# A change to a kernel

A Trainium2 kernel in raw Bass. Each change is traced through the code before it is run; then its result is given, and at the end why.

## The inputs

From the reference program:

~~~python
D_MODEL = 1024
BATCH = 1
SEQ = 256
DEPTH = 2
HEAD_DIM = 64
N_HEADS = D_MODEL // HEAD_DIM
SB_HEADS = N_HEADS // 4
DIL_HEADS = N_HEADS - SB_HEADS
DIL_PATTERNS = ((128, 1), (512, 4), (2048, 16))
DIL_GROUP_HEADS = DIL_HEADS // len(DIL_PATTERNS)
OUT_WIDTH = (SB_HEADS + DIL_GROUP_HEADS) * HEAD_DIM
BLOCK = 128
N_BUCKETS = 32
MAX_DISTANCE = 2048
D_FF = 2816
RWKV_HEAD = 64
RWKV_HEADS = D_MODEL // RWKV_HEAD
D_DECAY_LORA = 64
D_AAA_LORA = 64
D_GATE_LORA = 160
NORM_EPS = 1e-6
GN_EPS = 64e-5
NEG_INF = -1e30
N_EVEN = (DEPTH + 1) // 2
N_ODD = DEPTH // 2
GRID_W = 64
CTX_LEN = 256
Q_BLOCK = 128
ROPE_THETA = 10000.0
EPS = 1e-6
N_MOD = 6
N_BRANCH = 3
CONV_DIM = 512
CONV_WIDTH = 31
MLA_HEADS = 8
MLA_Q_RANK = 384
MLA_KV_RANK = 256
MLA_NOPE = 64
MLA_ROPE = 32
MLA_V = 64
MLA_QK = MLA_NOPE + MLA_ROPE
GQA_HEADS = 8
GQA_KV_HEADS = 2
GQA_HEAD_DIM = 64
GQA_GROUP = GQA_HEADS // GQA_KV_HEADS
FFN_CONV_WIDTH = 3
MLA_SCALE = MLA_QK ** -0.5
def setup_inputs(seed=0):
    out = dict(first_inputs(seed))
    for name, value in second_inputs(seed + 1).items():
        if name != "x":
            out[name + "_2"] = value
    return out
def setup_inputs(seed=0):
    import zlib
    import numpy as np
    out = dict(_drawn_inputs(seed))
    spreads = {}
    factors = {'attn_q_norm': 7.578,
     'attn_k_norm': 7.41,
     'rw_w1': 8.0,
     'rw_w2': 8.0,
     'rw_a1': 3.104,
     'rw_a2': 3.08,
     'rw_kk': 5.546,
     'rw_lnx_g': 2.925,
     'rw_lnx_b': 8.0,
     'ctx_2': 4.494,
     'b_mod_2': 5.698,
     'g_norm1_2': 8.0,
     'g_norm2_2': 3.517,
     'b_gate_2': 8.0,
     'conv_dw_b_2': 8.0,
     'conv_ln_g_2': 8.0,
     'conv_ln_b_2': 8.0,
     'g_q_a_2': 8.0,
     'w_q_b_2': 3.815,
     'g_kv_a_2': 8.0,
     'g_mla_q_2': 8.0,
     'g_mla_k_2': 8.0,
     'g_gqa_q_2': 8.0,
     'g_gqa_k_2': 8.0,
     'ffn_dw_b_2': 8.0}
    for name, (base, spread) in spreads.items():
        noise = np.random.default_rng([zlib.crc32(name.encode()), seed]).standard_normal(out[name].shape)
        drawn = base * np.exp(spread * noise) if base else spread * noise
        out[name] = __import__('jax').numpy.asarray(drawn.astype(out[name].dtype))
    for name, factor in factors.items():
        out[name] = (out[name] * factor).astype(out[name].dtype)
    return out
~~~

## The kernel

This version passes the check below. Parts that the changes do not touch are left out, as marked.

~~~python
from contextlib import ExitStack
import concourse.bass as bass
import concourse.mybir as mybir
import numpy as np
F32 = mybir.dt.float32
BF16 = mybir.dt.bfloat16
ALU = mybir.AluOpType
ACT = mybir.ActivationFunctionType
AX_X = mybir.AxisListType.X
P = 128
D = 1024
KT = D // P
S = 256
NT = S // P
HD = 64
# ... lines 16 to 24 left out
CONV, TAPS = 512, 31
QR, KVR = 384, 256
MH, NOPE, ROPE, QK = 8, 64, 32, 96
# ... lines 28 to 39 stand in the diff
VCOL = {}
NV = 0
for _name, _n in VECTORS:
    VCOL[_name] = NV
# ... lines 44 to 62 left out
def constants():
# ... lines 64 to 80 left out
    put("levels_t", np.concatenate([m.T for m in levels[1:]], 1))
    above = (i[:, None] < i[None]).astype(np.float32)
    keep = np.concatenate([above, np.ones((P, P), np.float32), above], 1)
    sb = np.concatenate([keep, np.where(keep > 0, 0, NEG), (i[:, None] >= i[None])], 1).astype(np.float32)
# ... lines 85 to 94 left out
def rope_constants():
    def tables(dim):
# ... lines 97 to 101 left out
        ang = np.concatenate([ang_r, ang_r, ang_c, ang_c], -1).T
# ... lines 103 to 118 left out
class Link:
    def __init__(self, eng, sem):
        self.eng, self.sem, self.n, self.loop = eng, sem, 0, 0
    def mark(self, ins):
        ins.then_inc(self.sem, 1)
        self.n += 1
    def wait(self):
        self.eng.wait_ge(self.sem, self.loop + self.n)
# ... lines 127 to 129 left out
class Weights:
# ... lines 131 to 133 left out
    def take(self, blocks=1):
        t, b = divmod(self.n, BLOCKS)
        if b == 0:
            self.pe.wait_ge(self.loaded[t % RING], 16 * (t // RING + 1))
            self.pending = t > 0
        self.n += blocks
        return self.ring[:, t % RING, b * P:(b + blocks) * P]
    def used(self, mm):
        if self.pending:
            mm.then_inc(self.freed, 1)
            self.pending = False
    def skip(self):
        self.n += -self.n % BLOCKS
def build(nc, d, out):
    tiles = d["weights"].shape[0]
    ctx = ExitStack()
    with ctx:
        def sb(name, cols, dt=F32, parts=P):
            return ctx.enter_context(nc.sbuf_tensor(name, [parts, cols], dt))
        def sem(name):
            return ctx.enter_context(nc.semaphore(name))
# ... lines 155 to 157 left out
        vec = sb("vec", NV)
# ... lines 159 to 163 left out
        ps = ctx.enter_context(nc.psum_tensor("ps", [P, 8, 512], F32))
        scratch = nc.dram_tensor("toeplitz_rows", [DIL_HEADS, 384], F32, kind="Internal")
        def V(name, i=0):
            return vec[:, VCOL[name] + i:VCOL[name] + i + 1]
        def C(name, n=P):
            return const[:, CCOL[name]:CCOL[name] + n]
        def carve(at, *shape, parts=P):
            n = int(np.prod(shape))
            v = arena[0:parts, at:at + n]
            if len(shape) == 2:
                v = v.rearrange("p (a b) -> p a b", a=shape[0])
            if len(shape) == 3:
                v = v.rearrange("p (a b c) -> p a b c", a=shape[0], b=shape[1])
            return v
# ... lines 178 to 204 left out
        rw_v = carve(12288, NT, D)
        b_tok, k_tok = carve(14336, D), carve(15360, D)
# ... lines 207 to 220 left out
        Aak, Arb, Ark = [[carve(24576 + 2048 * i + 512 * b, 4, P) for b in range(NB)] for i in range(3)]
        Am = [rstd[:, i, :].rearrange("p (n t) -> p n t", n=4) for i in range(2)]
        Xs = carve(16384, 2, 512)
# ... lines 224 to 233 stand in the diff
        rden = carve(10676, 2, 2)
        rope = carve(10800, ROPE_COLS)
        rot_m, rot_g = rope[0:QK, 0:QK], rope[:, P:2 * P]
# ... lines 237 to 257 left out
        STREAMS = [dict(i=0, x=cx, cond=1, layer=0, slot=0, rope=False, full=True, ready="c_ready", need=0),
                   dict(i=1, x=x[:], cond=0, layer=0, slot=S, rope=True, full=True, ready="x_ready", need=6),
                   dict(i=2, x=cx, cond=1, layer=1, slot=0, rope=False, full=False, ready="c_ready", need=2),
                   dict(i=3, x=x[:], cond=0, layer=1, slot=S, rope=True, full=True, ready="x_ready", need=8)]
        NORMS = {0: 6, 1: 8, 2: 10, 3: 11}
        FULL = {0: 0, 1: 1, 3: 2}
        HEADS = MH + GH
        MM_STREAM, MM_KEYS = 45, 10
        NORM_OF_FFN = {4: 8, 5: 10, 6: 13}
        loaded = [sem(f"tile_loaded{i}") for i in range(RING)]
        NAMES = """freed const_loaded x_loaded zero_set pe_step act_step dve_step pool_step
            sq_ready ss_ready std_ready h_ready x_ready gate_ready up_ready gate_used act_ready down_done
            mm_ready mm_evac proj_ready bias_in bias_mm bias_row bias_out bias_ready flip_ready flip_used
            v_ready v_evac qk_sq qk_ss qk_std qk_normed sb_z sb_abs sb_log sb_sp sb_cum sb_arg sb_w sb_o merged_ready
# ... lines 272 to 278 stand in the diff
        block = ctx.enter_context(nc.Block())
        @block.sync
        def _(sp):
            sp.dma_start(x[:], d["x"].rearrange("p (k t) -> p k t", k=KT)).then_inc(s["x_loaded"], 16)
            sp.dma_start(const[:], d["const"]).then_inc(s["const_loaded"], 16)
            sp.dma_start(vec[:], d["vec"]).then_inc(s["const_loaded"], 16)
# ... lines 285 to 287 left out
            with sp.Fori(1, rounds) as r:
                for t in range(RING):
                    sp.wait_ge(s["freed"], (r - 1) * RING + t + 1)
                    sp.dma_start(ring[:, t, :], d["weights"][bass.ds(r * RING + t, 1)].rearrange("a p n -> (a p) n"))\
# ... lines 292 to 295 left out
            sp.wait_ge(s["x_ready"], 10)
# ... lines 297 to 299 left out
        def _(pool):
# ... lines 301 to 303 left out
            pool.dma_start(sbc, d["sbc"]).then_inc(s["bias_in"], 16)
            nc.gpsimd.memset(zero_row[:], 0.0).then_inc(s["zero_set"], 1)
            pool.wait_ge(s["bias_row"], 1)
# ... lines 307 to 312 stand in the diff
                        if b < 2:
                            pool.wait_ge(s["inv_T"], 28 * c + 4 * l + b + 3)
                        else:
                            pool.wait_ge(s["inv_B"], 24 * c + 4 * l + b - 1)
                        at = CCOL["levels_t"] + l * P
                        mask = const[:, at:at + P].unsqueeze(1).broadcast_to((P, 4, P))
                        nc.gpsimd.tensor_tensor(Am[b % 2], At[b], mask, ALU.mult).then_inc(s["am_ready"], 1)
            pool.wait_ge(s["x_ready"], 5)
            pool.dma_start(cx.rearrange("p k t -> p (k t)"), d["ctx"]).then_inc(s["ctx_in"], 16)
            pool.dma_start(rope, d["rope"]).then_inc(s["ctx_in"], 16)
        @block.tensor
        def _(pe):
# ... lines 325 to 331 left out
            def pairs(count, kt, rhs):
                for p in range(count):
                    if mm_n[0] >= 4:
                        pe.wait_ge(s["mm_evac"], mm_n[0] - 3)
                    for m in range(2):
                        for k in range(kt):
                            mm = pe.matmul(ps[:, mm_n[0] % 4, m * S:(m + 1) * S], w.take(), rhs(k),
                                           start=(k == 0), stop=(k == kt - 1))
                            w.used(mm)
                    mm.then_inc(s["mm_ready"], 1)
                    mm_n[0] += 1
            def project_out(kt, rhs):
                for p in range(4):
                    for m in range(2):
                        for k in range(kt):
                            mm = pe.matmul(ps[:, p, m * S:(m + 1) * S], w.take(), rhs(k), start=(k == 0), stop=(k == kt - 1))
                            w.used(mm)
                    mm.then_inc(s["proj_ready"], 1)
            def ffn(n, h_need):
                base, t0 = n * FPAIRS, w.n // BLOCKS
                pe.wait_ge(s["h_ready"], h_need)
                pe.wait_ge(s["zero_set"], 1)
                for bank in range(4, 8):
                    pe.matmul(ps[:, bank, :], zero_row[:, 0:P], zero_row[:], start=True, stop=False, skip_group_check=True)
                def arrived(t, i):
                    pe.wait_ge(loaded[t % RING], 16 * i + 16 * (t // RING + 1))
                def project(t, i, bank, opening=False):
                    arrived(t, i)
                    for m in range(2):
                        for k in range(KT):
                            b = m * KT + k
                            mm = pe.matmul(ps[:, bank, m * S:(m + 1) * S], ring[:, t % RING, b * P:(b + 1) * P], h[:, k, :],
                                           start=(k == 0), stop=(k == KT - 1))
                            if b == 0 and not opening:
                                mm.then_inc(s["freed"], 1)
                    return mm
                def down(t, i, buf, j, last=False):
                    pe.wait_ge(s["act_ready"], base + j + 1)
                    arrived(t, i)
                    for r in range(2):
                        for m in range(KT):
                            b = r * KT + m
                            mm = pe.matmul(ps[:, 4 + m // 2, (m % 2) * S:(m % 2 + 1) * S],
                                           ring[:, t % RING, b * P:(b + 1) * P], act[:, buf, r, :],
                                           start=False, stop=last and r == 1, skip_group_check=True)
                            if b == 0:
                                mm.then_inc(s["freed"], 1)
                    mm.then_inc(s["down_done"], 1)
                project(t0, 0, 0, opening=(t0 == 0)).then_inc(s["gate_ready"], 1)
                project(t0 + 1, 0, 1).then_inc(s["up_ready"], 1)
                with pe.Fori(0, (FPAIRS - 1) // 2) as i:
                    for half in range(2):
                        t, j = t0 + 2 + 3 * half, 2 * i + half
                        bank = 2 * ((half + 1) % 2)
                        pe.wait_ge(s["gate_used"], base + j)
                        pe.wait_ge(s["act_ready"], base + j)
                        project(t, i, bank).then_inc(s["gate_ready"], 1)
                        project(t + 1, i, bank + 1).then_inc(s["up_ready"], 1)
                        down(t + 2, i, half, j)
                down(t0 + 3 * FPAIRS - 1, 0, 0, FPAIRS - 1, last=True)
                w.n += 3 * FPAIRS * BLOCKS
# ... lines 393 to 395 left out
            def attention(h_need):
                pe.wait_ge(s["h_ready"], h_need)
                pairs(8, KT, lambda k: h[:, k, :])
                for g in range(2):
                    for k in range(KT):
                        wv = w.take(4)
                        for t in range(NT):
                            mm = pe.matmul(ps[:, 4 + 2 * g + t, :], h[:, k, t * P:(t + 1) * P], wv,
                                           start=(k == 0), stop=(k == KT - 1))
                            w.used(mm)
# ... lines 406 to 474 left out
            def rwkv(h_need):
# ... lines 476 to 487 left out
                def widen(rows, i):
                    pe.wait_ge(s["mm_evac"], mm0 + i + 1)
                    for p in range(4):
                        pe.wait_ge(s["mm_evac"], mm_n[0] - 3)
                        for m in range(2):
                            for k, n in enumerate(rows):
                                mm = pe.matmul(ps[:, mm_n[0] % 4, m * S:(m + 1) * S], w.take()[0:n, :], lora[0:n, i + k, :],
                                               start=(k == 0), stop=(k == len(rows) - 1))
                                w.used(mm)
# ... lines 497 to 528 left out
                rows = [slice(0, HD), slice(HD, P)]
                for c in range(NT):
                    for b in range(NB):
                        n = 3 * (NB * c + b)
                        for i, src in enumerate((rw_b, rw_k)):
# ... lines 534 to 537 left out
                            for p, (m, half) in enumerate(heads[b]):
                                mm = pe.matmul(ps[:, 2 * i + p // 2, (p % 2) * S:(p % 2 + 1) * S], src[rows[half], m, c * P:(c + 1) * P],
                                               AR[rows[half], m, c].rearrange("p w t -> p (w t)"), start=True, stop=True)
# ... lines 541 to 545 left out
                        for p, (m, half) in enumerate(heads[b]):
                            mm = pe.matmul(ps[:, 4, p * P:(p + 1) * P], AR[rows[half], m, c, 0], rw_b[rows[half], m, c * P:(c + 1) * P],
# ... lines 548 to 569 left out
                    for b, p, m, half in where:
                        o, v = ps[:, half, m * HD:(m + 1) * HD], rw_v[:, c, m * P + half * HD:m * P + (half + 1) * HD]
                        mm = pe.matmul(o, Aak[b][:, p], v, start=True, stop=(c == 0))
                        if c:
                            mm = pe.matmul(o, AR[rows[half], m, c, 0], S0[rows[half], m, :], start=False, stop=True)
# ... lines 575 to 581 left out
                    for b, p, m, half in where:
                        o, v = ps[rows[half], 4 + 2 * half + m // 4, (m % 4) * P:(m % 4 + 1) * P], rw_v[:, c, m * P + half * HD:m * P + (half + 1) * HD]
                        pe.matmul(o, Us[:, half, m * HD:(m + 1) * HD], Arb[b][:, p], start=True, stop=False)
                        mm = pe.matmul(o, v, Ark[b][:, p], start=False, stop=(c == 0))
                        if c:
                            mm = pe.matmul(o, S0[rows[half], m, :], AR[rows[half], m, c, 1], start=False, stop=True)
                    mm.then_inc(s["rw_y"], 1)
                    if c == 0:
                        for b, p, m, half in where:
                            f = slice(m * P + half * HD, m * P + (half + 1) * HD)
                            o = ps[rows[half], 2 + half, m * HD:(m + 1) * HD]
# ... lines 593 to 596 left out
                head_sums(y, 0, "gn_sum")
                pe.wait_ge(s["gn_sq"], 1)
                head_sums(xx, 4, "gn_ss")
# ... lines 600 to 614 stand in the diff
                    for k in range(kt):
                        mm = pe.matmul(ps[rows, mm_n[0] % 4, m * S:(m + 1) * S], w.take()[:, 0:rows.stop - rows.start], rhs(k),
                                       start=(k == 0), stop=(k == kt - 1))
                        w.used(mm)
                mm.then_inc(s["mm_ready"], 1)
                mm_n[0] += 1
            def stream(t):
# ... lines 622 to 635 left out
                wv = [w.take() for _ in range(KT)]
                for tt in range(NT):
                    for k in range(KT):
                        mm = pe.matmul(ps[:, mm_n[0] % 4, tt * S:tt * S + P], h[:, k, tt * P:(tt + 1) * P], wv[k],
                                       start=(k == 0), stop=(k == KT - 1))
                        w.used(mm)
# ... lines 642 to 645 left out
                pe.wait_ge(s["in_sq"], i + 1)
# ... lines 647 to 653 left out
                pe.matmul(ps[:, 7, 0:S], C("head_ones"), sq_g[:, 4, :], start=True, stop=True).then_inc(s["in_ss"], 1)
                if full:
                    pairs(12, KT, hk)
                pe.wait_ge(s["in_normed"], i + 1)
# ... lines 658 to 660 left out
                for p in range(MH // 2):
                    pe.wait_ge(s["mm_evac"], mm_n[0] - 3)
                    wk = [w.take() for _ in range(2)]
                    for half in range(2):
                        for k in range(2):
                            mm = pe.matmul(ps[0:HD, mm_n[0] % 4, half * S:(half + 1) * S], wk[k][:, half * HD:(half + 1) * HD], kva[:, k, :],
                                           start=(k == 0), stop=(k == 1))
                            w.used(mm)
# ... lines 669 to 671 left out
                for k in range(2):
                    wv = w.take(4)
                    for tt in range(NT):
                        mm = pe.matmul(ps[:, (mm_n[0] + tt) % 4, :], kva[:, k, tt * P:(tt + 1) * P], wv, start=(k == 0), stop=(k == 1))
                        w.used(mm)
# ... lines 677 to 679 left out
                if full:
                    n = FULL[i]
                    for src, bank, need, ready in ((conv, 4, "glu_in", "glu_sum"), (sq, 5, "glu_sq", "glu_ss")):
# ... lines 683 to 746 left out
                pe.wait_ge(s["glu_out"], n + 1)
# ... lines 748 to 755 left out
                ffn(4 + n, NORMS[i] + 2)
# ... lines 757 to 759 left out
            ffn(0, 1)
# ... lines 761 to 763 left out
            ffn(1, 3)
            norm(3)
            ffn(2, 4)
            norm(4)
# ... lines 768 to 774 stand in the diff
                    pe.wait_ge(s[left[t["i"]][0]], left[t["i"]][1])
                norm(NORMS[t["i"]])
                stream(t)
        @block.scalar
        def _(actv):
# ... lines 780 to 782 left out
            def norm(n, src, need):
# ... lines 784 to 786 left out
                a(std[:, 0, 0:S], ps[:, 4, 0:S], ACT.Sqrt, bias=NORM_EPS, scale=1.0 / D).then_inc(s["std_ready"], 1)
            def ffn(n):
                base = n * FPAIRS
                def step(j, buf, first=False):
                    actv.wait_ge(s["gate_ready"], base + j + 1)
                    if not first:
                        actv.wait_ge(s["act_ready"], base + j - 1)
                    a(silu_g[:, buf, :], ps[:, 2 * buf, :], ACT.Silu).then_inc(s["gate_used"], 1)
                step(0, 0, True)
                step(1, 1, True)
                with actv.Fori(1, (FPAIRS - 1) // 2) as i:
                    for half in range(2):
                        step(2 * i + half, half)
                step(FPAIRS - 1, 0)
# ... lines 801 to 805 left out
            def attention():
# ... lines 807 to 820 left out
                def take_biases(banks):
                    for b in banks:
                        actv.wait_ge(s["flip_ready"], b + 1)
                        rows = ps[:, 1 + b % 3, :].rearrange("p (n w) -> p n w", n=2)
                        a(bias[:, 2 * b:2 * b + 2, P:SBW], rows, ACT.Copy)
                        a(bias[:, 2 * b:2 * b + 2, 0:P], rows[:, :, P:S], ACT.Copy).then_inc(s["flip_used"], 1)
# ... lines 827 to 836 left out
            def rwkv():
                mm0 = mm_n[0]
                def evac(dst, func, bias=0.0, last=True, rows=P, m=None):
                    actv.wait_ge(s["mm_ready"], mm_n[0] + 1)
                    src = ps[0:rows, mm_n[0] % 4, :]
                    src = src.rearrange("p (m t) -> p m t", m=2) if m is None else src[:, m * S:(m + 1) * S]
# ... lines 843 to 846 left out
                evac(lora[0:64, 0, :], ACT.Tanh, rows=64, m=0)
                evac(lora[0:64, 1, :], ACT.Copy, rows=64, m=0)
                evac(lora[:, 2, :], ACT.Sigmoid, m=0, last=False)
                evac(lora[0:32, 3, :], ACT.Sigmoid, rows=32, m=1)
# ... lines 851 to 877 left out
            def conv_ffn(n):
                base, at = n * FPAIRS, (n - 4) * FPAIRS
                def step(j, buf, first=False):
                    if not first:
                        actv.wait_ge(s["conv_done"], 4 * (at + j - 1))
                    else:
                        actv.wait_ge(s["h_ready"], NORM_OF_FFN[n])
                    for side, (need, done) in enumerate((("gate_ready", "gate_used"), ("up_ready", "up_used"))):
# ... lines 886 to 889 left out
                    actv.wait_ge(s["conv_done"], 4 * (at + j) + 4)
                    if not first:
                        actv.wait_ge(s["act_ready"], base + j - 1)
                    a(silu_g[:, buf, :], tc[buf][:, 0:2, :].rearrange("p m t -> p (m t)"), ACT.Silu).then_inc(s["silu_ready"], 1)
# ... lines 894 to 899 left out
            def stream(t):
                i, full, slot, l = t["i"], t["full"], t["slot"], t["layer"]
                def evac(dst, func=ACT.Copy, bias=0.0, last=True, rows=slice(0, P), cols=slice(0, 512), fold=2):
                    actv.wait_ge(s["mm_ready"], mm_n[0] + 1)
                    src = ps[rows, mm_n[0] % 4, cols]
# ... lines 905 to 915 left out
                a(k_m[NOPE:QK, :, slot:slot + S], ps[NOPE:QK, mm_n[0] % 4, S:2 * S].unsqueeze(1).broadcast_to((ROPE, MH, S)), ACT.Copy)                    .then_inc(s["mm_evac"], 1)
# ... lines 917 to 929 left out
                actv.wait_ge(s["in_ss"], i + 1)
# ... lines 931 to 935 left out
                root(stds[:, 6, :], ps[:, 7, 0:S], HD).then_inc(s["in_std"], 1)
                if full:
                    for m in range(24):
                        evac(gates[:, m, :], ACT.Sigmoid, bias=V("b_gate", 24 * l + m), cols=slice((m % 2) * S, (m % 2 + 1) * S), fold=0,
                             last=m % 2 == 1)
                    for p in range(MH // 2):
                        evac(q_m[0:QK, 2 * p:2 * p + 2, :], rows=slice(0, QK))
                for p in range(MH // 2):
                    evac(k_m[0:NOPE, 2 * p:2 * p + 2, slot:slot + S], rows=slice(0, NOPE))
                for tt in range(NT):
                    evac(v_m[:, slot // P + tt, :], fold=0)
                if full:
                    n = FULL[i]
                    actv.wait_ge(s["glu_ss"], n + 1)
                    root(std[:, 0, 0:S], ps[:, 5, 0:S], CONV).then_inc(s["glu_std"], 1)
                    actv.wait_ge(s["glu_norm"], n + 1)
                    for k in range(4):
                        ins = a(conv[:, k, :], conv[:, k, :], ACT.Silu, bias=V("conv_ln_b", 4 * l + k))
                    ins.then_inc(s["glu_out"], 1)
# ... lines 955 to 976 left out
            actv.wait_ge(s["const_loaded"], 32)
            norm(0, x[:], (s["x_loaded"], 16))
            ffn(0)
# ... lines 980 to 985 stand in the diff
            norm(4, x[:], (s["x_ready"], 4))
# ... lines 987 to 995 stand in the diff
                norm(NORMS[t["i"]], t["x"], (s[t["ready"]], t["need"]) if t["need"] else (s["ctx_in"], 32))
                stream(t)
        @block.vector
        def _(dve):
            link = Link(dve, s["dve_step"])
            tt, ts, stt = nc.vector.tensor_tensor, nc.vector.tensor_scalar, nc.vector.scalar_tensor_tensor
            def norm(n, src, gain):
                dve.wait_ge(s["std_ready"], n + 1)
                link(nc.vector.reciprocal(rstd[:, 0, 0:S], std[:, 0, 0:S]))
# ... lines 1005 to 1012 stand in the diff
                    if not first:
                        dve.wait_ge(s["down_done"], base + j - 1)
                    tt(act[:, buf].rearrange("p r t -> p (r t)"), ps[:, 2 * buf + 1, :], silu_g[:, buf, :], ALU.mult)\
                        .then_inc(s["act_ready"], 1)
                step(0, 0, True)
                step(1, 1, True)
# ... lines 1019 to 1024 stand in the diff
                    xb = x[:, 2 * b:2 * b + 2, :].rearrange("p m t -> p (m t)")
                    ins = stt(out=xb, in0=ps[:, 4 + b, :], scalar=0.5, in1=xb, op0=ALU.mult, op1=ALU.add)
                ins.then_inc(s["x_ready"], 1)
            def add_projection(n):
                for p in range(4):
                    dve.wait_ge(s["proj_ready"], 4 * n + p + 1)
                    xb = x[:, 2 * p:2 * p + 2, :].rearrange("p m t -> p (m t)")
                    ins = tt(xb, xb, ps[:, p, :], ALU.add)
                ins.then_inc(s["x_ready"], 1)
            def distance_bias():
                dve.wait_ge(s["bias_mm"], 1)
                dve.wait_ge(s["bias_in"], 64)
                tt(drow[:, 0:TOEP], ps[0:DIL_HEADS, 7, 0:TOEP], dmask, ALU.add).then_inc(s["bias_row"], 1)
            def attention(mm0):
# ... lines 1039 to 1052 left out
                for i in range(SB_HEADS):
                    link.mark(stt(out=z_neg[:, i, :], in0=ps[:, i, 0:SBW], scalar=SCALE, in1=neg, op0=ALU.mult, op1=ALU.add))
                dve.wait_ge(s["sb_log"], 1)
                link.wait()
                link(tt(flat(z_sp), flat(z_sp), flat(z_log), ALU.add))
# ... lines 1058 to 1073 left out
                for j in range(GROUP):
                    L, b = logit[:, j % 2], 1 + 3 * (j % 2)
                    dve.wait_ge(s["dl_s"], j + 1)
                    link(stt(out=L, in0=ps[:, b:b + 3, 0:SBW], scalar=SCALE, in1=bias[:, 3 * j:3 * j + 3, :],
                             op0=ALU.mult, op1=ALU.add))
# ... lines 1079 to 1093 left out
            def rwkv(mm0):
# ... lines 1095 to 1099 left out
                def mix(i, which):
                    for k in range(KT):
                        ins = stt(out=mixed[i % 2][:, k, :], in0=xx[:, k, :], scalar=V("rw_mix", which * KT + k), in1=h[:, k, :],
                                  op0=ALU.mult, op1=ALU.add)
# ... lines 1104 to 1110 left out
                for m in range(KT):
                    for c in range(NT):
                        link.mark(nc.vector.tensor_tensor_scan(cum[:, NT * m + c, 1:P + 1], C("ones"), rw_b[:, m, c * P:(c + 1) * P], 0.0,
                                                               ALU.mult, ALU.add))
                link.wait()
                link(nc.vector.tensor_copy(mid.unsqueeze(2), cum[:, :, P // 2:P // 2 + 1]))
                tt(cum, cum, mid.unsqueeze(2).broadcast_to((P, 2 * KT, P + 1)), ALU.subtract).then_inc(s["rw_pow"], 1)
                ts(one_less, vec[:, VCOL["k_a"]:VCOL["k_a"] + KT], -1.0, 1.0, ALU.mult, ALU.add)
# ... lines 1119 to 1169 left out
                rows = [slice(0, HD), slice(HD, P)]
                for c in range(NT):
                    for b in range(NB):
# ... lines 1173 to 1186 left out
                        tt(Tt[b], Tt[b], wide("ident"), ALU.add).then_inc(s["inv_T"], 1)
                    with dve.Fori(0, 6) as l:
                        for b in range(NB):
# ... lines 1190 to 1192 left out
                            tt(rf, rf, ps[:, 5 + 2 * (b % 2), :], ALU.add).then_inc(s["inv_T"], 1)
# ... lines 1194 to 1242 left out
            def conv_ffn(n, t):
                base, at, l = n * FPAIRS, (n - 4) * FPAIRS, t["layer"]
                xb, cond = t["x"], t["cond"]
# ... lines 1246 to 1248 left out
                def step(j, buf, first=False):
                    dve.wait_ge(s["gate_used"], base + j + 1)
                    dve.wait_ge(s["up_used"], at + j + 1)
                    for tap in range(3):
                        for q in range(4):
# ... lines 1254 to 1258 left out
                            dve.wait_ge(link.sem, link.loop + link.n - 3 + (0 if tap == 1 else q))
# ... lines 1260 to 1263 left out
                            else:
                                ins.then_inc(s["conv_done"], 1)
                    dve.wait_ge(s["silu_ready"], at + j + 1)
                    dve.wait_ge(s["conv_done"], 4 * (at + j) + 4)
# ... lines 1268 to 1286 left out
            def stream(t, mm):
# ... lines 1288 to 1296 left out
                tt(sq_g[:, 4, :], key, key, ALU.mult).then_inc(s["in_sq"], 1)
                dve.wait_ge(s["in_std"], i + 1)
# ... lines 1299 to 1310 left out
                scale(key, V("g_gqa_k", l), stds[:, 6, :]).then_inc(s["in_normed"], 1)
                if full:
# ... lines 1313 to 1318 left out
                    for tap in range(TAPS):
                        for b in range(4):
                            wt = V("conv_w", (TAPS * l + tap) * 4 + b)
                            src = glu[:, b, tap:tap + S]
                            if tap == 0:
                                link.mark(ts(conv[:, b, :], src, wt, V("conv_b", 4 * l + b), ALU.mult, ALU.add))
                                continue
                            dve.wait_ge(link.sem, link.n - 3)
                            link.mark(stt(out=conv[:, b, :], in0=src, scalar=wt, in1=conv[:, b, :], op0=ALU.mult, op1=ALU.add))
                    link.wait()
                    nc.vector.memset(nmax, 0.0).then_inc(s["glu_in"], 1)
                    dve.wait_ge(s["glu_sum"], n + 1)
                    for b in range(4):
                        link.mark(stt(out=conv[:, b, :], in0=ps[:, 4, 0:S], scalar=-1.0 / CONV, in1=conv[:, b, :], op0=ALU.mult, op1=ALU.add))
                    link.wait()
                    tt(flat(sq[:, 0:4, :]), flat(conv), flat(conv), ALU.mult).then_inc(s["glu_sq"], 1)
                    dve.wait_ge(s["glu_std"], n + 1)
# ... lines 1336 to 1338 left out
                    ins.then_inc(s["glu_norm"], 1)
# ... lines 1340 to 1356 left out
                if t["rope"]:
                    over = lambda v, parts, n: v[0:parts].unsqueeze(1).broadcast_to((parts, n, S))
# ... lines 1359 to 1368 left out
                    link.mark(tt(flat(q_m[0:QK]), flat(q_m[0:QK]), flat(sq[0:QK]), ALU.add))
                    tt(flat(q_g), flat(q_g), flat(sq_g[:, 0:4, :]), ALU.add)
                    tt(key, key, sq_g[:, 4, :], ALU.add)
# ... lines 1372 to 1375 left out
                    link(tt(kf, kf, sq[0:QK], ALU.add))
                nc.vector.memset(rden, 0.0).then_inc(s["roped"], 1)
                keys, base = slot + S, HEADS * n
                def row_max(j):
# ... lines 1380 to 1382 left out
                    link(nc.vector.tensor_reduce(nmax[:, j % 2, :], ps[:, 2 * (j % 2):2 * (j % 2) + 2, 0:keys], AX_X, ALU.max))
# ... lines 1384 to 1396 left out
                for b in range(3):
                    for p in range(4):
# ... lines 1399 to 1408 left out
                        link.mark(tt(o, o, g, ALU.add))
                link.wait()
                nc.vector.memset(rden, 0.0).then_inc(s["merged_ready"], 1)
                for p in range(4):
                    dve.wait_ge(s["proj_ready"], 4 * (2 + n) + p + 1)
                    for m in range(2):
                        xb = t["x"][:, 2 * p + m, :]
                        ins = stt(out=xb, in0=ps[:, p, m * S:(m + 1) * S], scalar=mod[l][:, 16 + 2 * p + m, t["cond"]:t["cond"] + 1], in1=xb,
                                  op0=ALU.mult, op1=ALU.add)
                ins.then_inc(s[t["ready"]], 1)
                mod_norm(NORMS[i] + 1, t["x"], "g_norm2", l, t["cond"], 1)
                conv_ffn(4 + n, t)
            dve.wait_ge(s["const_loaded"], 32)
            distance_bias()
            norm(0, x, lambda k: V("ffn_norm", k))
            ffn(0)
# ... lines 1425 to 1440 stand in the diff
            for t in STREAMS:
                mod_norm(NORMS[t["i"]], t["x"], "g_norm1", t["layer"], t["cond"], 0)
                stream(t, mm)
                mm += MM_STREAM if t["full"] else MM_KEYS
ARENA = 31580
def blocks_of(m, by="m"):
    k, n = m.shape
    kp, mp = -(-k // P) * P, -(-n // P) * P
    if (kp, mp) != (k, n):
        m = np.pad(m, ((0, kp - k), (0, mp - n)))
    b = m.reshape(kp // P, P, mp // P, P)
    return (b.transpose(2, 0, 1, 3) if by == "m" else b.transpose(0, 2, 1, 3)).reshape(-1, P, P)
def ffn_blocks(gate, up, down):
    out = []
    for j in range(FPAIRS + 1):
        if j < FPAIRS:
            out += [blocks_of(gate[:, 256 * j:256 * j + 256]), blocks_of(up[:, 256 * j:256 * j + 256])]
        if j > 0:
            out.append(blocks_of(down[256 * j - 256:256 * j], "k"))
    return out
def stream_blocks(a, l, full):
    cuts, at = {}, 0
    for name, width in (("value", CONV), ("gate", CONV), ("qa", QR), ("kva", KVR), ("kr", ROPE), ("gq", GH * HD), ("gk", GKV * HD),
                        ("gv", GKV * HD), ("merge", 3 * D)):
        cuts[name] = a["w_in_2"][l][:, at:at + width]
        at += width
    gq = cuts["gq"].reshape(D, GKV, 4, HD).transpose(0, 2, 1, 3).reshape(D, GH * HD)
    go = a["w_gqa_o_2"][l].reshape(GKV, 4, HD, D).transpose(1, 0, 2, 3).reshape(GH * HD, D)
    q_b = a["w_q_b_2"][l].reshape(QR, MH, QK)
    kv_b = a["w_kv_b_2"][l].reshape(KVR, MH, NOPE + HD)
    keys = [blocks_of(kv_b[:, :, :NOPE].reshape(KVR, -1)), blocks_of(kv_b[:, :, NOPE:].reshape(KVR, -1), "k")]
    if not full:
        out = [blocks_of(cuts[n]) for n in ("kva", "kr", "gk", "gv")] + keys
        return out + [padding(out)]
    out = [blocks_of(cuts["kva"]), blocks_of(cuts["qa"]), blocks_of(cuts["kr"]), blocks_of(gq), blocks_of(cuts["gk"]), blocks_of(cuts["gv"]),
           blocks_of(cuts["gate"]), blocks_of(cuts["value"]), blocks_of(cuts["merge"])]
    out += [blocks_of(q_b[:, j]) for j in range(MH)] + keys
    out += [blocks_of(m) for m in (a["w_conv_out_2"][l], a["w_mla_o_2"][l], go, a["w_out_2"][l])]
# ... lines 1479 to 1483 left out
def pack_weights(a):
    out = []
    ffn = lambda l, i: ffn_blocks(a["ffn_w_gate"][l, i], a["ffn_w_up"][l, i], a["ffn_w_down"][l, i])
    out += ffn(0, 0)
# ... lines 1488 to 1490 left out
    out.append(blocks_of(np.concatenate([sbq[:, :2 * nsb], dl[:, :2 * ndl]], 1)))
    v = np.concatenate([sbq[:, 2 * nsb:], dl[:, 2 * ndl:]], 1)
    out += [blocks_of(v[:, :512], "k"), blocks_of(v[:, 512:], "k")]
    out.append(blocks_of(a["attn_w_out"][0]))
    out += ffn(0, 1)
# ... lines 1496 to 1508 stand in the diff
            ("lnx_b", "rw_lnx_b"), ("b_mod", "b_mod_2"), ("g_norm1", "g_norm1_2"), ("g_norm2", "g_norm2_2"),
# ... lines 1510 to 1516 stand in the diff
        rows[n] = np.pad(a[m], ((0, 0), (0, P - QK)))
    return np.ascontiguousarray(np.concatenate([rows[n].reshape(-1, P) for n, _ in VECTORS]).T)
def feature_major(t):
    n, f = t.shape
    return np.ascontiguousarray(t.T.reshape(f // P, P, n).transpose(1, 0, 2).reshape(P, -1))
def kernel(**inputs):
    import concourse.bacc as bacc
    from concourse.bass_utils import run_bass_kernel_spmd
    a = {k: np.asarray(v) for k, v in inputs.items()}
    const, sbc, one_hot, dmask = constants()
# ... lines 1527 to 1532 stand in the diff
    d = {n[3:]: nc.dram_tensor(n, v.shape, F32, kind="ExternalInput").ap() for n, v in arrays.items()}
    out = nc.dram_tensor("out", [P, KT * S], F32, kind="ExternalOutput").ap()
    build(nc, d, out)
    got = run_bass_kernel_spmd(nc, [arrays], core_ids=[0]).results[0]["out"]
    return np.ascontiguousarray(got.reshape(P, KT, S).transpose(2, 1, 0).reshape(1, S, D))
~~~

## The check

Each version is built for the chip and then run in the instruction-level simulator with its race detector on. The run must end, and the outputs must be finite and agree with the reference within bounds. A version can fail by a data race, a semaphore race, a deadlock, NaN or inf, wrong values, a read of memory that it has not written, or a refusal by the build. The simulator fills memory that was never written with NaN and refuses most reads of bytes that still belong to an earlier tile.

## Change 1, to the kernel above

~~~diff
--- before.py
+++ after.py
@@ -28,12 +28,15 @@
 GH, GKV = 8, 2
 DEPTH = 2
 ROPE_COLS = 2 * P + 4 * S
+MOD_GROUP = 3
+MOD_GROUPS = DEPTH * 48 // MOD_GROUP
+MOD_BUFS = 3
 RING = 6
 BLOCKS = 16
 TILE = BLOCKS * P
 VECTORS = [("ffn_norm", 4 * KT), ("mix_norm", 2 * KT), ("rw_mix", 6 * KT), ("w0", KT), ("a0", KT), ("k_k", KT),
            ("k_a", KT), ("r_k", KT), ("lnx_g", KT), ("lnx_b", KT), ("q_norm", 1), ("k_norm", 1),
-           ("cond", 2 * KT), ("b_mod", 2 * 48), ("g_norm1", 2 * KT), ("g_norm2", 2 * KT), ("b_gate", 2 * 24),
+           ("b_mod", 2 * 48), ("g_norm1", 2 * KT), ("g_norm2", 2 * KT), ("b_gate", 2 * 24),
            ("conv_b", 2 * 4), ("conv_ln_g", 2 * 4), ("conv_ln_b", 2 * 4), ("g_q_a", 2 * 3), ("g_kv_a", 2 * 2),
            ("ffn_dw_b", 2 * 44), ("ffn_dw_w", 2 * 3 * 44), ("conv_w", 2 * TAPS * 4),
            ("g_mla_q", 2), ("g_mla_k", 2), ("g_gqa_q", 2), ("g_gqa_k", 2)]
@@ -224,10 +227,14 @@
         Us = carve(17408, 2, 512)
         S0 = std[:, 0, :].rearrange("p (m v) -> p m v", m=KT)
         y = h
+        mod_w = carve(16384, MOD_BUFS, MOD_GROUP * D)
+        mod_prod = [carve(4096 + 6144 * i, MOD_GROUP, 2, D) for i in range(2)]
+        cond_rows = carve(25600, 2, D)
+        mod_part = carve(28000, 4, 2 * MOD_GROUP)
+        mod_sums = carve(31040, DEPTH * 48 // MOD_GROUP, 2 * MOD_GROUP)
         gp = [carve(4096 + 1032 * i, 4, S + 2) for i in range(2)]
         tc = [carve(6160 + 1024 * i, 4, S) for i in range(2)]
         cx = carve(8400, KT, S)
-        cond_act = carve(10448, 2, KT)
         mod = [carve(10464 + 96 * l, 48, 2) for l in range(DEPTH)]
         gain_mod = carve(10656, KT)
         nmax = carve(10672, 2, 2)
@@ -272,7 +279,7 @@
             dl_s dl_max dl_e dl_p dl_t dl_pt dl_o out_done
             mix_ready rw_pow rw_decay rw_sq rw_ss rw_sqrt rw_rk rw_bs rw_scaled rw_turn rw_turned rwA rwA_evac am_ready inv_B inv_Bs inv_C inv_T
             rw_x rw_xs rw_u rw_us rw_y rw_s rw_ys rw_s0 gn_sum gn_sq gn_ss gn_std
-            ctx_in c_ready cond_ready mod_mm up_used conv_done silu_ready in_sq in_ss in_std in_normed glu_in glu_sum glu_sq glu_ss glu_std glu_norm glu_out
+            ctx_in c_ready cond_in cond_ready mod_in mod_times mod_used mod_done up_used conv_done silu_ready in_sq in_ss in_std in_normed glu_in glu_sum glu_sq glu_ss glu_std glu_norm glu_out
             mq_sq mq_ss mq_std mq_normed mk_sq mk_ss mk_std mk_normed rot_m_done rot_used roped at_s at_max at_e at_p at_t at_pt at_o at_out""".split()
         sems = {n: sem(n) for n in NAMES}
         s = sems
@@ -307,6 +314,21 @@
             pool.dma_start(scratch.ap()[:, 0:TOEP], drow[:, 0:TOEP]).then_inc(s["bias_out"], 16)
             pool.wait_ge(s["bias_out"], 16)
             pool.dma_start(flipped, bass.AP(scratch, 0, [[1, P], [384, DIL_HEADS], [1, S]])).then_inc(s["bias_ready"], 16)
+            pool.wait_ge(s["x_ready"], 2)
+            pool.dma_start(cond_rows.rearrange("p c k -> p (c k)"), d["cond"].broadcast_to((P, 2 * D))).then_inc(s["cond_in"], 16)
+            for g in range(MOD_BUFS):
+                pool.dma_start(mod_w[:, g, :], d["mod_weights"][g]).then_inc(s["mod_in"], 16)
+            pool.wait_ge(s["cond_ready"], 1)
+            for g in range(MOD_GROUPS):
+                pool.wait_ge(s["mod_in"], 16 * (g + 1))
+                if g >= 2:
+                    pool.wait_ge(s["mod_used"], g - 1)
+                nc.gpsimd.tensor_tensor(mod_prod[g % 2], mod_w[:, g % MOD_BUFS, :].rearrange("p (n k) -> p n k", n=MOD_GROUP).unsqueeze(2)
+                                        .broadcast_to((P, MOD_GROUP, 2, D)),
+                                        cond_rows.unsqueeze(1).broadcast_to((P, MOD_GROUP, 2, D)), ALU.mult).then_inc(s["mod_times"], 1)
+                if g + MOD_BUFS < MOD_GROUPS:
+                    pool.wait_ge(s["mod_times"], g + 1)
+                    pool.dma_start(mod_w[:, g % MOD_BUFS, :], d["mod_weights"][g + MOD_BUFS]).then_inc(s["mod_in"], 16)
             for c in range(NT):
                 for l in range(6):
                     for b in range(NB):
@@ -600,15 +622,6 @@
                 pe.wait_ge(s["merged_ready"], 2)
                 project_out(KT, lambda k: y[:, k, :])
                 w.skip()
-            def modulation():
-                pe.wait_ge(s["cond_ready"], 1)
-                pe.wait_ge(s["x_ready"], 6)
-                for l in range(DEPTH):
-                    for m in range(48):
-                        for k in range(KT):
-                            mm = pe.matmul(ps[:, 6 + l, 2 * m:2 * m + 2], w.take(), cond_act[:, :, k], start=(k == 0), stop=(k == KT - 1))
-                            w.used(mm)
-                mm.then_inc(s["mod_mm"], 1)
             def one(widths, kt, rhs):
                 pe.wait_ge(s["mm_evac"], mm_n[0] - 3)
                 for m, rows in widths:
@@ -768,7 +781,6 @@
             rwkv(5)
             norm(5)
             ffn(3, 6)
-            modulation()
             left = {1: ("c_ready", 2), 2: ("x_ready", 8), 3: ("mk_std", 3)}
             for t in STREAMS:
                 if t["i"]:
@@ -980,6 +992,8 @@
             norm(1, x[:], (s["x_ready"], 1))
             attention()
             norm(2, x[:], (s["x_ready"], 2))
+            actv.wait_ge(s["cond_in"], 16)
+            a(cond_rows, cond_rows, ACT.Silu).then_inc(s["cond_ready"], 1)
             ffn(1)
             norm(3, x[:], (s["x_ready"], 3))
             ffn(2)
@@ -987,9 +1001,6 @@
             rwkv()
             norm(5, x[:], (s["x_ready"], 5))
             ffn(3)
-            actv.wait_ge(s["x_ready"], 5)
-            a(cond_act, vec[:, VCOL["cond"]:VCOL["cond"] + 2 * KT].rearrange("p (c k) -> p c k", c=2), ACT.Silu)\
-                .then_inc(s["cond_ready"], 1)
             for t in STREAMS:
                 if t["i"] == 0:
                     actv.wait_ge(s["x_ready"], 6)
@@ -1005,8 +1016,18 @@
                 for k in range(KT):
                     ins = stt(out=h[:, k, :], in0=src[:, k, :], scalar=gain(k), in1=rstd[:, 0, 0:S], op0=ALU.mult, op1=ALU.mult)
                 ins.then_inc(s["h_ready"], 1)
-            def ffn(n):
+            def ffn(n, mod_at=None):
                 base = n * FPAIRS
+                def sum_products(i, half):
+                    for q in range(2):
+                        g = mod_at + 4 * (i - 1) + 2 * half + q
+                        dve.wait_ge(s["mod_times"], g + 1)
+                        nc.vector.tensor_reduce(mod_part[:, 2 * half + q, :], mod_prod[q].rearrange("p n c k -> p (n c) k"), AX_X, ALU.add)\
+                            .then_inc(s["mod_used"], 1)
+                    if half == 1:
+                        dve.wait_ge(s["mod_used"], g + 1)
+                        nc.vector.tensor_copy(mod_sums[:, bass.ds(mod_at + 4 * (i - 1), 4), :], mod_part).then_inc(s["mod_done"], 1)
+                        dve.wait_ge(s["mod_done"], mod_at // 4 + i)
                 def step(j, buf, first=False):
                     dve.wait_ge(s["gate_used"], base + j + 1)
                     dve.wait_ge(s["up_ready"], base + j + 1)
@@ -1019,6 +1040,8 @@
                 with dve.Fori(1, (FPAIRS - 1) // 2) as i:
                     for half in range(2):
                         step(2 * i + half, half)
+                        if mod_at is not None:
+                            sum_products(i, half)
                 step(FPAIRS - 1, 0)
                 dve.wait_ge(s["down_done"], base + FPAIRS)
                 for b in range(4):
@@ -1425,16 +1448,16 @@
             norm(1, x, lambda k: V("mix_norm", k))
             attention(0)
             norm(2, x, lambda k: V("ffn_norm", KT + k))
-            ffn(1)
+            ffn(1, 0)
             norm(3, x, lambda k: V("ffn_norm", 2 * KT + k))
-            ffn(2)
+            ffn(2, MOD_GROUPS // 2)
             norm(4, x, lambda k: V("mix_norm", KT + k))
             rwkv(8)
             norm(5, x, lambda k: V("ffn_norm", 3 * KT + k))
             ffn(3)
-            dve.wait_ge(s["mod_mm"], 1)
             for l in range(DEPTH):
-                link(tt(mod[l], ps[:, 6 + l, 0:96].rearrange("p (m c) -> p m c", c=2),
+                sums = mod_sums.rearrange("p g n -> p (g n)")[:, 96 * l:96 * l + 96]
+                link(tt(mod[l], sums.rearrange("p (m c) -> p m c", c=2),
                         vec[:, VCOL["b_mod"] + 48 * l:VCOL["b_mod"] + 48 * l + 48].unsqueeze(2).broadcast_to((P, 48, 2)), ALU.add))
             dve.wait_ge(s["ctx_in"], 32)
             mm = 8 + 27
@@ -1496,13 +1519,15 @@
     out += ffn(1, 0)
     out += [blocks_of(a[n][0]) for n in ("rw_w1", "rw_a1", "rw_g1", "rw_w2", "rw_a2", "rw_g2", "rw_wr", "rw_wk", "rw_wv", "rw_wo")]
     out += ffn(1, 1)
-    out += [blocks_of(a["w_mod_2"][l]) for l in range(DEPTH)]
     for l, full in ((0, True), (0, True), (1, False), (1, True)):
         out += stream_blocks(a, l, full)
     b = np.concatenate(out)
     n = -(-len(b) // BLOCKS)
     b = np.concatenate([b, np.zeros((n * BLOCKS - len(b), P, P), np.float32)])
     return np.ascontiguousarray(b.reshape(n, BLOCKS, P, P).transpose(0, 2, 1, 3).reshape(n, P, TILE))
+def pack_modulation(a):
+    t = a["w_mod_2"].transpose(0, 2, 1).reshape(MOD_GROUPS, MOD_GROUP, P, D).transpose(0, 2, 1, 3)
+    return np.ascontiguousarray(t).reshape(MOD_GROUPS, P, MOD_GROUP * D)
 def pack_vectors(a):
     rows = {n: a[m] for n, m in (("ffn_norm", "ffn_norm"), ("mix_norm", "mix_norm"), ("rw_mix", "rw_mix"), ("w0", "rw_w0"),
             ("a0", "rw_a0"), ("k_k", "rw_kk"), ("k_a", "rw_ka"), ("r_k", "rw_rk"), ("lnx_g", "rw_lnx_g"),
@@ -1510,7 +1535,6 @@
             ("b_gate", "b_gate_2"), ("conv_b", "conv_dw_b_2"), ("conv_ln_g", "conv_ln_g_2"), ("conv_ln_b", "conv_ln_b_2"),
             ("g_q_a", "g_q_a_2"), ("g_kv_a", "g_kv_a_2"), ("ffn_dw_b", "ffn_dw_b_2"), ("ffn_dw_w", "ffn_dw_w_2"),
             ("conv_w", "conv_dw_w_2"))}
-    rows["cond"] = np.concatenate([a["c_2"].ravel(), a["c_ctx_2"].ravel()])
     for n, m in (("q_norm", "attn_q_norm"), ("k_norm", "attn_k_norm"), ("g_gqa_q", "g_gqa_q_2"), ("g_gqa_k", "g_gqa_k_2")):
         rows[n] = np.concatenate([a[m], a[m]], 1)
     for n, m in (("g_mla_q", "g_mla_q_2"), ("g_mla_k", "g_mla_k_2")):
@@ -1527,6 +1551,7 @@
     order = [GROUP * g + j for j in range(GROUP) for g in range(3)]
     arrays = {"x": feature_major(a["x"][0]), "weights": pack_weights(a), "vec": pack_vectors(a), "const": const,
               "rel_bias": np.ascontiguousarray(a["rel_bias"][:, order]), "one_hot": one_hot, "dmask": dmask, "sbc": sbc,
+              "cond": np.concatenate([a["c_2"], a["c_ctx_2"][None]]).reshape(1, 2 * D), "mod_weights": pack_modulation(a),
               "ctx": feature_major(a["ctx_2"][0]), "rope": rope_constants()}
     nc = bacc.Bacc("TRN2", target_bir_lowering=False, num_devices=1)
     arrays = {f"in_{n}": v for n, v in arrays.items()}
~~~

### Trace

1. Hunks in order.
 - Constants: MOD_GROUP=3, MOD_GROUPS=2*48/3=32, MOD_BUFS=3. `cond` leaves VECTORS.
 - Carves: `mod_w`, `mod_prod`, `cond_rows`, `mod_part` and `mod_sums` added; `cond_act` dropped.
 - Semaphores: `mod_mm` out; `cond_in`, `mod_in`, `mod_times`, `mod_used`, `mod_done` in.
 - Pool: a `cond` DMA, three prefetches, 32 multiplies, 29 refills.
 - PE: `modulation()` and its banks 6 and 7 removed, with its waits on `cond_ready` and `x_ready` 6.
 - ACT: the Silu moves to before `ffn(1)`, on `cond_rows`.
 - DVE: `sum_products` inside `ffn(1, 0)` and `ffn(2, 16)`; `mod` is built from `mod_sums`.
 - Host: modulation blocks leave the weight stream; `pack_modulation` and `cond` become inputs.

2. Arena ranges, in fp32 columns.
 - `mod_prod` is 2 x 3*2*1024 = 4096..16384. `mod_w` is 3*3072 = 16384..25600. `cond_rows` is 25600..27648. `mod_part` is 28000..28024. `mod_sums` is 32*6 = 31040..31232, below ARENA 31580.
 - The new ranges are mutually disjoint. `mod_prod[1]` covers `mod` at 10464, but `mod` is written after `ffn(3)`.
 - Does rwkv overwrite `mod_sums`? The printed Ark ends at 24576+4096+2048 = 30720 if NB is 4, below 31040. Other rwkv carves are left out, so no more can be said.

3. Do the new writes hit attention data still in use? Pool starts with `pool.wait_ge(s["x_ready"], 2)`. DVE makes the second `x_ready` increment in `add_projection(0)`, after `proj_ready` from PE matmuls over attention's result. The printed chain puts attention's consumers before these writes.

4. Multiply operands. `mod_w[:, g % 3]` is viewed as [128,3,1,1024] broadcast to [128,3,2,1024], and `cond_rows` as [128,1,2,1024] broadcast to the same. That is a partition dim and three free dims; all operands are SBUF, so the PSUM ban on GPSIMD does not apply. The output carve has the same shape.

5. Does the conditioning arrive? ACT waits `cond_in` 16, its only DMA, then writes Silu in place and raises `cond_ready` to 1; Pool waits for that before group 0. ACT had passed `norm(2)` at `x_ready` 2, so Pool's DMA is already allowed. No cycle.

6. `mod_prod` reuse by hand.
 - g=0 and g=1 need no wait. At g=2 Pool waits `mod_used` 1, the reduce of group 0, which last read buffer 0. At g=17 it waits 16, the last reduce in `ffn(1)`. At g=31 it waits 30, reached in `ffn(2)`.
 - DVE: FPAIRS=11, so i runs 1..4. With mod_at 0, g runs 0..15; with 16, it runs 16..31. g%2 equals q, matching `mod_prod[q]`. `mod_times` g+1 precedes each reduce.
 - Pool does not need a later DVE phase to feed an earlier one, so this handshake does not deadlock.

7. `mod_part`: the copy at half 1 waits `mod_used` g+1, covering all four reduces. Then `mod_done` is awaited at mod_at//4+i: 1..4, then 5..8. The next trip's reduces come after that wait. `mod_sums` rows are 4*(i-1)+mod_at, ending at 28..31. Ordered.

8. `mod_w` refills. After multiply g Pool waits `mod_times` g+1, then refills slot g%3 with group g+3. The multiply has finished reading, so write-after-read closes.

9. Now the arrival side of `mod_w`. The lines are
 `pool.dma_start(mod_w[:, g, :], d["mod_weights"][g]).then_inc(s["mod_in"], 16)` three times, then `pool.wait_ge(s["mod_in"], 16 * (g + 1))`.
 - All three prefetches are issued with no wait between them, on one semaphore. At g=0 the wait is 16, and up to 48 increments are outstanding from groups 0, 1 and 2.
 - Is the 16 guaranteed to be group 0's? The Trainium skill's DMA page says a DMA's engines finish independently, each posting its own +1, and that two DMAs in flight sharing one semaphore let a wait pass before the earlier has fully landed; it calls for one semaphore per in-flight slot. Eight engines of group 0 plus eight early ones of groups 1 and 2 make 16.
 - Does sharing the GpSimd queue close it? The same page says two DMAs through one engine are not ordered in completion, and that nothing orders the 16 engines.
 - Does `cond_ready` close it? That waits only for `cond_in`, from another DMA; it does not cover `mod_in`.

10. Later trips of the same wait.
 - At g=1, wait 32: groups 1, 2 and 3 may be in flight, since group 3 was issued at the end of g=0. At g=15, wait 256: groups 15, 16 and 17 are candidates. At g=30, wait 496: groups 30 and 31. At g=31, wait 512 is the full total and is sound.
 - So waits 0 through 30 can be met by different increments.
 - The printed weight stream differs: `loaded = [sem(f"tile_loaded{i}") ...]` gives each ring slot its own semaphore. `const_loaded` 32 and `ctx_in` 32 wait for the total of their two printed DMAs.

11. Removed PE waits. Stream 0 still has ACT waiting `x_ready` 6 before its norm. PE's norm body is left out, so its wait cannot be quoted. DVE's old `mod_mm` wait guarded PSUM reads that no longer exist; `mod_sums` is covered by `mod_done`.

12. Weight stream: 768 blocks removed is 48 tiles, a multiple of RING 6, so tile residues do not change.

13. Values: `w_mod_2` transposed and split gives row g*384+n*128+p; flat sums index (3g+n)*2+c matches `(m c)` with 96 per layer. `cond` order is c_2 then c_ctx, as before. `cond` is gone from VECTORS and from `rows`, so the columns stay consistent.

14. Weighing. Data layout, buffer reuse and loop counts close. The unclosed place is `mod_in`: from the first wait, three concurrent DMAs feed one count, and the wait does not identify group 0. A stale read of `mod_w` would follow from that, but the ambiguous wait itself comes first. The forecast is a semaphore race found at Pool's `mod_in` wait; the remaining doubt is whether the detector treats same-queue DMA increments as ordered.

Verdict before the run: it fails with a semaphore race (chance of passing: 17 in 100).

### Result

The version failed with a semaphore race.

~~~text
SemaphoreRace: Pool (I-157) waits for semaphore $191 mod_in >= 16, which can be met by Pool (I-152) (incremented it to 16) and also by Pool (I-154) (incremented it to 48): on hardware the wait may pass after either.
~~~

## Trying a fix

Step 9 found this fault: I-152 and I-154 are two of the three unwaited prefetches on $191 mod_in, whose full counts reach 16 and 48, so the wait for 16 need not mean group 0. Each slot of mod_w needs its own semaphore; step 10's later waits need it too.

~~~diff
--- before.py
+++ after.py
@@ -280,5 +280,5 @@
             mix_ready rw_pow rw_decay rw_sq rw_ss rw_sqrt rw_rk rw_bs rw_scaled rw_turn rw_turned rwA rwA_evac am_ready inv_B inv_Bs inv_C inv_T
             rw_x rw_xs rw_u rw_us rw_y rw_s rw_ys rw_s0 gn_sum gn_sq gn_ss gn_std
-            ctx_in c_ready cond_in cond_ready mod_in mod_times mod_used mod_done up_used conv_done silu_ready in_sq in_ss in_std in_normed glu_in glu_sum glu_sq glu_ss glu_std glu_norm glu_out
+            ctx_in c_ready cond_in cond_ready mod_in0 mod_in1 mod_in2 mod_times mod_used mod_done up_used conv_done silu_ready in_sq in_ss in_std in_normed glu_in glu_sum glu_sq glu_ss glu_std glu_norm glu_out
             mq_sq mq_ss mq_std mq_normed mk_sq mk_ss mk_std mk_normed rot_m_done rot_used roped at_s at_max at_e at_p at_t at_pt at_o at_out""".split()
         sems = {n: sem(n) for n in NAMES}
@@ -318,8 +318,8 @@
             pool.dma_start(cond_rows.rearrange("p c k -> p (c k)"), d["cond"].broadcast_to((P, 2 * D))).then_inc(s["cond_in"], 16)
             for g in range(MOD_BUFS):
-                pool.dma_start(mod_w[:, g, :], d["mod_weights"][g]).then_inc(s["mod_in"], 16)
+                pool.dma_start(mod_w[:, g, :], d["mod_weights"][g]).then_inc(s[f"mod_in{g}"], 16)
             pool.wait_ge(s["cond_ready"], 1)
             for g in range(MOD_GROUPS):
-                pool.wait_ge(s["mod_in"], 16 * (g + 1))
+                pool.wait_ge(s[f"mod_in{g % MOD_BUFS}"], 16 * (g // MOD_BUFS + 1))
                 if g >= 2:
                     pool.wait_ge(s["mod_used"], g - 1)
@@ -329,5 +329,5 @@
                 if g + MOD_BUFS < MOD_GROUPS:
                     pool.wait_ge(s["mod_times"], g + 1)
-                    pool.dma_start(mod_w[:, g % MOD_BUFS, :], d["mod_weights"][g + MOD_BUFS]).then_inc(s["mod_in"], 16)
+                    pool.dma_start(mod_w[:, g % MOD_BUFS, :], d["mod_weights"][g + MOD_BUFS]).then_inc(s[f"mod_in{g % MOD_BUFS}"], 16)
             for c in range(NT):
                 for l in range(6):
~~~

Each slot now has one DMA in flight: its refill is issued after the slot's previous count was awaited, so 16 * (g // MOD_BUFS + 1) names exactly group g. The last waits are 160, 176 and 176, matching 10, 11 and 11 loads. Two more semaphores are taken, likely within the 256 on the core, of which some are reserved. The doubt left is an overlap of mod_sums or the early writes with carves in left-out lines. Chance of passing: 80 in 100.

The patched version passed the check.

The pass confirms that one semaphore per slot of `mod_w` removes the race, from the first wait through the refills; nothing else was changed. The simulator run says nothing of a chip, where the patched version was not run. The patch cures the fault and keeps three loads in flight, at the cost of two more semaphores. The doubt about carves in left-out lines did not show as a failure.

## Why change 1 failed

The deciding rule is on the Trainium skill's DMA page: the engines of a DMA finish independently, so a count shared by DMAs in flight, when it is below their full total, does not say whose data has landed.

Before the change the modulation weights came through `ring`, where `loaded` has one semaphore per slot, and `cond` came in `vec`, under the full total of `const_loaded`.

A chip could be harmed too: the same page reports stale partitions observed on trn2 from this sharing, so the multiply could read `mod_w` before group 0 had landed. This kernel on a chip: not run.

The trace in hindsight. Step 9 decided it: a wait of 16 against three unordered DMAs, and the `cond_ready` wait tested and found not to cover `mod_in`. Step 10 holds on a recount: at g=30 the wait is 496 with 512 issued, and of all the waits only g=31's 512 is the full total.

Step 3 rested partly on left-out lines, since the call of `add_projection(0)` is not printed; step 2 leaves other rwkv carves open. The message settles step 14's doubt about same-queue increments: the detector does not treat them as ordered. The patched version leaves the carves, handshake and packing alone, so its pass supports steps 2 to 8, 12 and 13 in the simulator only.

To carry over. When a change prefetches several buffers by DMA on one running semaphore count, compare each wait with the total that may have been issued by then. An increment above the wait's value is safe only when its DMA is ordered after the wait, or after the increments that the wait counts. Where it is ordered after neither, even on one issuing queue, give each in-flight slot its own semaphore or issue the later DMA after the wait.
